# A change to a kernel

A Trainium2 kernel in raw Bass. Each change is traced through the code before it is run; then its result is given, and at the end why.

## The inputs

From the reference program:

~~~python
D_MODEL = 1024
BATCH = 1
SEQ = 256
DEPTH = 4
GRID_W = 64
CTX_LEN = 256
N_MIXERS = 3
EPS = 1e-6
NEG_INF = -1e30
ROPE_BASE = 10000.0
ADA_STD = 0.02
A_HEADS = 16
A_KV_HEADS = 4
A_HEAD_DIM = 64
A_WINDOW = 128
A_BLOCK = 128
A_WIDTH = A_HEADS * A_HEAD_DIM
A_KV_WIDTH = A_KV_HEADS * A_HEAD_DIM
A_IN = 2 * A_WIDTH + 2 * A_KV_WIDTH
B_HEADS = 8
B_NOPE = 128
B_ROPE = 64
B_VDIM = 128
B_Q_RANK = 256
B_KV_RANK = 128
B_BLOCK = 128
B_WIDTH = B_HEADS * B_VDIM
B_IN = B_Q_RANK + B_KV_RANK + B_ROPE + B_WIDTH
C_HEADS = 4
C_QK_DIM = 128
C_V_DIM = 256
C_QK_WIDTH = C_HEADS * C_QK_DIM
C_WIDTH = C_HEADS * C_V_DIM
C_CONV = 5
C_CHUNK = 128
C_IN = 2 * C_QK_WIDTH + 3 * C_WIDTH + 4 * C_HEADS
F_BIAS = 3.0
DEPTH_2 = 1
ATTN_HEADS = 8
ATTN_HD = 64
ATTN_WIDTH = ATTN_HEADS * ATTN_HD
DILATED_PATTERNS = ((128, 1), (512, 4), (2048, 16))
ATTN_BLOCK = 128
DN_HEADS = 4
DN_KD = 128
DN_VD = 128
DN_QK_WIDTH = DN_HEADS * DN_KD
DN_V_WIDTH = DN_HEADS * DN_VD
CONV_K = 4
DN_CHUNK = 64
def setup_inputs(seed=0):
    out = dict(first_inputs(seed))
    for name, value in second_inputs(seed + 1).items():
        if name != "x":
            out[name + "_2"] = value
    return out
def setup_inputs(seed=0):
    import zlib
    import numpy as np
    out = dict(_drawn_inputs(seed))
    spreads = {}
    factors = {'l0_sink': 8.0,
     'l1_g_qa': 3.266,
     'l3_sink': 8.0,
     'norm1_w_2': 4.444,
     'dt_bias_2': 4.01,
     'dn_norm_w_2': 7.798,
     'b_router_2': 64.0,
     'b1_2': 64.0,
     'b2_2': 64.0,
     'norm2_w_2': 8.0}
    for name, (base, spread) in spreads.items():
        noise = np.random.default_rng([zlib.crc32(name.encode()), seed]).standard_normal(out[name].shape)
        drawn = base * np.exp(spread * noise) if base else spread * noise
        out[name] = jnp.asarray(drawn.astype(out[name].dtype))
    for name, factor in factors.items():
        out[name] = (out[name] * factor).astype(out[name].dtype)
    return out
~~~

## The kernel

This version passes the check below. Parts that the changes do not touch are left out, as marked.

~~~python
from contextlib import ExitStack
import concourse.bass as bass
from concourse import mybir
F32 = mybir.dt.float32
I32 = mybir.dt.int32
U32 = mybir.dt.uint32
ALU = mybir.AluOpType
ACT = mybir.ActivationFunctionType
AX = mybir.AxisListType.X
P = 128
D = 1024
KT = D // P
LAT = 256
CTX = 256
TOK = LAT + CTX
TT = TOK // P
CH = 512
SLOTS = 3
EPS = 1e-6
NEG = -1e30
class Signal:
    def __init__(self, sem):
        self.sem, self.base = sem, 0
    def at(self, n):
        return self.base + n
    def passed(self, n):
        self.base += n
class Chain:
    def __init__(self, sem):
        self.sem, self.n = sem, 0
    def add(self, ins):
        self.n += 1
        return ins.then_inc(self.sem, 1)
    def link(self, eng, ins):
        self.add(ins)
        eng.wait_ge(self.sem, self.n)
class WeightStream:
    def __init__(self, slots, landed, used):
        self.slots, self.landed, self.used = slots, landed, used
        self.chunks, self.first, self.issued = [], {}, 0
    def add(self, name, w, cuts=None):
        self.first[name] = len(self.chunks)
        rows, cols = w.shape
        kt = rows // P
        cuts = cuts or [*range(0, cols, CH * KT // kt), cols]
        for a, b in zip(cuts, cuts[1:]):
            self.chunks.append((w[:, a:b].rearrange("(k p) n -> p k n", p=P), kt))
# ... lines 48 to 51 left out
    def load_until(self, sp, end):
        while self.issued < min(len(self.chunks), end + SLOTS):
            n = self.issued
            if n >= SLOTS:
                sp.wait_ge(self.used.sem, n - SLOTS + 1)
            sp.dma_start(self.view(n), self.chunks[n][0]).then_inc(self.landed[n % SLOTS].sem, 16)
            self.issued += 1
    def wait(self, pe, n):
        pe.wait_ge(self.landed[n % SLOTS].sem, 16 * (n // SLOTS + 1))
def constant_tables():
    import numpy as np
    p = np.arange(P)
    t = np.arange(LAT)
# ... lines 65 to 72 stand in the diff
    swap[p[0::2], p[1::2]] = 1.0
    tabs["swap"] = swap
    inv = np.float32(10000.0) ** (-np.arange(16, dtype=np.float32) / np.float32(16))
    ang = np.concatenate([(t // 64).astype(np.float32)[:, None] * inv, (t % 64).astype(np.float32)[:, None] * inv], -1)
    tabs["cos"] = np.cos(ang).T[(p % 64) // 2]
# ... lines 78 to 92 left out
    for b in (1, 2, 4, 8, 16, 32, 64):
        low = ((r // b) % 2 == 1) & (c // b == r // b - 1)
# ... lines 95 to 101 left out
    at, n = {}, 0
    for k, v in tabs.items():
        at[k] = (n, n + v.shape[1])
        n += v.shape[1]
    return np.concatenate([np.asarray(v, np.float32) for v in tabs.values()], 1), at
VECTOR_ROWS = [
# ... lines 108 to 115 left out
def layers_and_experts_kernel(nc, t, consts_at, out):
    ctx = ExitStack()
    with ctx:
        def sb(name, shape, dt=F32):
            return ctx.enter_context(nc.sbuf_tensor(name, shape, dt))
# ... lines 121 to 123 left out
        HT = sb("HT", [P, KT, TOK])
        RING_N = SLOTS * KT * CH
        ARENA_N = 22656
        BIG = sb("BIG", [P, RING_N + ARENA_N])
        PW = sb("PW", [P, 4096])
        n_const = consts_at["partition"][1]
# ... lines 130 to 136 stand in the diff
        RSTD, RMS = PW[:, 0:TOK], PW[:, TOK:2 * TOK]
        SM = sb("SM", [P, 720])
        ST = sb("ST", [P, 64])
        ring = BIG[:, 0:RING_N].rearrange("p (s n) -> p s n", s=SLOTS)
        class Arena:
            def __init__(self, at=0):
                self.at = at
            def take(self, *shape):
                n = 1
                for s in shape:
                    n *= s
                v = BIG[:, RING_N + self.at:RING_N + self.at + n]
                self.at += n
                assert self.at <= ARENA_N, self.at
                names = "abcd"[:len(shape)]
                return v.rearrange(f"p ({' '.join(names)}) -> p {' '.join(names)}",
                                   **dict(zip(names, shape))) if len(shape) > 1 else v
        YT = BIG[:, RING_N:RING_N + KT * TOK].rearrange("p (k t) -> p k t", k=KT)
        SQ = BIG[:, RING_N + KT * TOK:RING_N + 2 * KT * TOK].rearrange("p (k t) -> p k t", k=KT)
        PS = ctx.enter_context(nc.psum_tensor("PS", [P, 8, 512], F32))
        def const(name):
            a, b = consts_at[name]
            return CONST[:, a:b]
        ident, ones = const("ident"), const("ones")
# ... lines 161 to 163 left out
        for r, rows in enumerate(VECTOR_ROWS):
# ... lines 165 to 168 left out
        def col(name):
            r, a, b = col_at[name]
            return COLS[:, r, a:b]
# ... lines 172 to 176 left out
            return BC[:, bc_at[name][0]:bc_at[name][1]]
        landed = [sem(f"chunk_landed{i}") for i in range(SLOTS)]
# ... lines 179 to 189 stand in the diff
                ws.add("l1_w_uq", t["l1_w_uq"])
                ws.add("l1_w_ukv", t["l1_w_ukv"])
            if i == 0:
                ws.add("l0_w_ada_gate", t[ADA[0]][:, 2 * D:])
# ... lines 194 to 197 left out
        for part in (slice(3584, 3592), slice(0, 1536), slice(3072, 3584)):
            ws.add("w_in_2_rest", t["w_in_2"][:, part])
        ws.add("w_out_2", t["w_out_2"])
        ws.first["end"] = len(ws.chunks)
        def modulation_chunks(l, a, b, name=None):
            return [(l, c, ws.first[name or ADA[l]] + c - (a if name else 0)) for c in range(a, b)]
        BESIDE = {0: modulation_chunks(0, 4, 6, "l0_w_ada_gate") + [x for l in (1, 2, 3) for x in modulation_chunks(l, 0, 6)],
                  3: modulation_chunks(4, 0, 12)}
# ... lines 206 to 212 stand in the diff
        S = {n: sem(n) for n in names}
        def at(name, n):
            return S[name].sem, S[name].at(n)
        def tile_signals(ends):
            said, n = [], 0
            for chunk in ends:
                n += chunk is None
# ... lines 220 to 266 stand in the diff
        def square(act, k, tok, sq):
            nc.scalar.activation(sq[:, k, tok], XT[:, k, tok], ACT.Square).then_inc(S["squares_ready"].sem, 1)
        def sum_squares(pe, tok, sums, sq):
            for k in range(KT):
                pe.wait_ge(*at("squares_ready", k + 1))
                ins = nc.tensor.matmul(sums, ones, sq[:, k, tok], start=(k == 0), stop=(k == KT - 1))
            ins.then_inc(S["square_sum_ready"].sem, 1)
        def add_squares(pool, tok):
            for k in range(1, KT):
                pool.wait_ge(*at("squares_ready", k + 1))
# ... lines 277 to 279 left out
            ins.then_inc(S["squares_added"].sem, 1)
        def sum_added(pe, tok, sums):
            pe.wait_ge(*at("squares_added", 1))
            nc.tensor.matmul(sums, ones, SQ[:, 0, tok], start=True, stop=True).then_inc(S["square_sum_ready"].sem, 1)
        def root(act, sums, tok, nth=0):
            act.wait_ge(*at("square_sum_ready", nth + 1))
            nc.scalar.activation(RMS[:, tok], sums, ACT.Sqrt, bias=const("eps"), scale=1.0 / D).then_inc(S["rms_ready"].sem, 1)
        def inverse(dve, tok, nth=0):
            dve.wait_ge(*at("rms_ready", nth + 1))
            dve_chain.link(dve, nc.vector.reciprocal(RSTD[:, tok], RMS[:, tok]))
        def residual(dve, tok):
# ... lines 291 to 302 stand in the diff
                act.wait_ge(*at("normed_ready", nth * KT + k + 1))
                nc.scalar.activation(HT[:, k, tok], HT[:, k, tok], ACT.Identity, bias=modulation(l)[:, 3 * KT * part + k, s:s + 1],
                                     scale=GAIN[:, k, s:s + 1]).then_inc(S["h_ready"].sem, 1)
        def norm_vector(dve, l, g_pre, streams, part=0):
            norm_gain(dve, l, g_pre, streams, part)
            for tok in (LATENT, CONTEXT)[:streams]:
                norm_rows(dve, tok)
        def norm_scalar(act, l, streams, part=0):
            for s, tok in enumerate((LATENT, CONTEXT)[:streams]):
                modulate_rows(act, l, s, tok, nth=s, part=part)
# ... lines 313 to 324 left out
        def first_tiles(pe, pending, tiles, product):
            if pending:
                nc.tensor.matmul(PS[:, 6, 0:LAT], ones, SQ[:, 0, CONTEXT], start=True, stop=True).then_inc(
                    S["square_sum_ready"].sem, 1)
            for s, tok in enumerate((LATENT, CONTEXT)):
                for j, streams, done in tiles:
                    if pending and tok is LATENT and j == 3:
                        sum_added(pe, CONTEXT, PS[:, 7, 0:LAT])
                    if s < streams:
                        for k in range(KT):
                            if not pending:
                                pe.wait_ge(*at("h_ready", s * KT + k + 1))
                            elif tok is CONTEXT:
                                pe.wait_ge(*at("h_ready", k + 1))
                            ins = product(j, k, tok)
                        if s == streams - 1:
                            ins.then_inc(done[0], 1)
        def norm_passed(streams, pending=False):
            S["normed_ready"].passed(KT if pending else KT * streams)
            S["h_ready"].passed(KT if pending else KT * streams)
            if pending:
                S["residual_ready"].passed(KT)
                S["squares_ready"].passed(KT)
                S["squares_added"].passed(1)
                S["square_sum_ready"].passed(2)
                S["rms_ready"].passed(2)
# ... lines 351 to 404 stand in the diff
                    dve.wait_ge(*at("transposed", k + 1))
                    nc.vector.tensor_copy(XT[:, k, :], PS[:, k % 6, :]).then_inc(S["transposed_taken"].sem, 1)
                inverse(dve, ALL)
                dve.wait_ge(*at("cond_ready", 1))
                for j in range(len(mods.job)):
                    mods.take(dve, j)
# ... lines 411 to 417 stand in the diff
            S[n].passed(1)
        S["squares_ready"].passed(KT)
        mods.passed()
        def project_out(l, ot, streams):
            first = ws.first[f"l{l}_w_out"]
            tiles = [(s, m) for s in range(streams) for m in range(KT)]
            done, n_plain = tile_signals([first + m // 4 if s == streams - 1 and m % 4 == 3 else None for s, m in tiles])
            beside = streams == 2
            with nc.Block() as block:
# ... lines 427 to 434 left out
                def _(pe):
                    def sum_tiles():
                        pe.wait_ge(*at("c_ready", 1))
                        nc.tensor.matmul(PS[:, 4, 0:LAT], ones, SQ[:, 0, LATENT], start=True, stop=True).then_inc(
                            S["square_sum_ready"].sem, 1)
# ... lines 440 to 457 left out
                def _(act):
                    def squares():
                        for k in range(KT):
                            act.wait_ge(*at("residual_ready", k + 1))
                            square(act, k, LATENT, SQ)
                    act.wait_ge(*at("b_ready", 1))
                    for j, (s, m) in enumerate(tiles):
                        act.wait_ge(*done[j])
                        tok = slice(s * LAT, (s + 1) * LAT)
# ... lines 467 to 482 left out
                def _(dve):
                    def sum_tiles(s):
                        tok = slice(s * LAT, (s + 1) * LAT)
# ... lines 486 to 490 left out
                        ins.then_inc(S["c_ready"].sem, 1)
# ... lines 492 to 515 left out
        def rope_mix(x, n):
            nc.tensor.matmul(PS[:, 4 + n % 2, 0:LAT], const("swap"), x[:, 0:LAT], start=True, stop=True).then_inc(
                S["rope_mixed"].sem, 1)
        def rope_turn(dve, x, n, tmp):
            dve.wait_ge(*at("rope_mixed", n + 1))
            nc.vector.tensor_tensor(tmp, PS[:, 4 + n % 2, 0:LAT], const("sin"), ALU.mult).then_inc(S["rope_taken"].sem, 1)
# ... lines 522 to 524 left out
        def attention(units, scale, score, value, mask_of, sink, gate, together=True, mods=None, parts=1):
            probs = PW[:, 0:2048].rearrange("p (b h k) -> p b h k", b=2, h=2)
            turned = PW[:, 2048:4096].rearrange("p (b h k) -> p b h k", b=2, h=2)
# ... lines 528 to 532 left out
            N = len(units)
            def cols(u):
# ... lines 535 to 543 stand in the diff
                    ws.load_until(sp, mods.end if mods else ws.done)
                @block.tensor
                def _(pe):
# ... lines 547 to 554 left out
                    def turn(i):
                        for h in range(2):
                            pe.wait_ge(*at("probs_ready", 2 * i + h + 1))
                            if i >= 1:
                                pe.wait_ge(*at("turned_copied", 2 * i + h - 1))
                            for j, kt in enumerate(units[i][2]):
                                ins = nc.tensor.transpose(PS[:, 4 + h, j * P:(j + 1) * P],
                                                          probs[:, i % 2, h, kt * P:(kt + 1) * P], ident)
                            ins.then_inc(S["probs_turned"].sem, 1)
                    def mix(i):
                        pe.wait_ge(*at("turned_copied", 2 * i + 2))
                        if i >= (1 if mods else 2):
                            pe.wait_ge(*at("heads_taken", i if mods else i - 1))
# ... lines 568 to 571 left out
                        for j, h in order:
                            lhs, place = value(units[i], h, kts[j])
                            ins = nc.tensor.matmul(place(heads_at(i)), lhs, turned[:, i % 2, h, j * P:(j + 1) * P],
# ... lines 575 to 582 stand in the diff
                        if i + 2 < N:
                            scores(i + 2)
                        modulate(i, 0)
                        turn(i)
# ... lines 587 to 591 left out
                def _(act):
                    def exps(i):
# ... lines 594 to 597 left out
                        for h in range(2):
                            nc.scalar.activation(probs[:, i % 2, h, a:b], PS[:, 2 * (i % 2) + h, a:b], ACT.Exp,
                                                 bias=nm[:, i % 2, h:h + 1], scale=scale,
                                                 accum_out=den[:, i % 2, h:h + 1]).then_inc(S["scores_used"].sem, 1)
                            if sink is not None:
                                head = 2 * units[i][0] + h
                                nc.scalar.activation(es[:, i % 2, h:h + 1], sink[:, head:head + 1], ACT.Exp,
                                                     bias=nm[:, i % 2, h:h + 1]).then_inc(S["exp_ready"].sem, 1)
                    def copies(i):
                        n = len(units[i][2]) * P
                        if i >= 2:
                            act.wait_ge(*at("heads_ready", i - 1))
                        for h in range(2):
# ... lines 611 to 618 stand in the diff
                        if i + 1 < N:
                            exps(i + 1)
# ... lines 621 to 624 left out
                def _(dve):
# ... lines 626 to 656 left out
                    def gates(i):
                        dve.wait_ge(*at("heads_ready", i + 1))
                        o, z, src = gate(units[i], heads_at(i))
                        if z is None:
                            nc.vector.tensor_copy(o, src).then_inc(S["heads_taken"].sem, 1)
# ... lines 662 to 669 stand in the diff
                    for i in range(N):
                        normalise(i)
                        modulate(i, 0)
                        if i + 2 < N:
# ... lines 674 to 683 left out
        def window_layer(i, need_ctx):
            w_in = f"l{i}_w_in"
            first = ws.first[w_in]
            a = Arena()
            qt, kt_, zt = a.take(8, TOK), a.take(2, TOK), a.take(8, TOK)
# ... lines 689 to 702 stand in the diff
                def _(sp):
                    ws.load_until(sp, first + 5)
# ... lines 705 to 709 left out
                def _(pe):
# ... lines 711 to 714 left out
                            pe.wait_ge(*at("rope_taken", n - 1))
                        rope_mix((qt if kind == "q" else kt_)[:, m, :], n)
# ... lines 717 to 724 stand in the diff
                                ws.wait(pe, first + c)
                            w = ws.view(first + c)
                            pe.wait_ge(*at("tile_taken", j - 3))
                            if j == 8:
                                pe.wait_ge(*at("h_ready", KT if pending else 2 * KT))
                            for k in range(KT):
                                if kind == "v":
                                    ops = HT[:, k, m * P:(m + 1) * P], w[:, k, x:x + tok]
                                else:
                                    ops = w[:, k, x:x + P], HT[:, k, 0:tok]
                                ins = nc.tensor.matmul(PS[:, j % 4, 0:tok], *ops, start=(k == 0), stop=(k == KT - 1))
                            ins.then_inc(done[j][0], 1)
                        if 1 <= j <= len(roped):
# ... lines 738 to 747 stand in the diff
                        nc.scalar.activation(dst, PS[:, j % 4, 0:tok], ACT.Silu if kind == "z" else ACT.Copy).then_inc(
                            S["tile_taken"].sem, 1)
                @block.vector
                def _(dve):
# ... lines 752 to 758 stand in the diff
                        rope_turn(dve, (qt if kind == "q" else kt_)[:, m, :], n, tmp)
                    for h in range(4):
# ... lines 761 to 767 stand in the diff
            S["rope_taken"].passed(len(roped))
            ws.done = first + 5
            def score(h, u, k, out, part):
                half = slice(64 * h, 64 * h + 64)
# ... lines 772 to 785 left out
        def latent_layer():
# ... lines 787 to 794 left out
            tiles = [("low", m, c_in) for m in range(3)] + [("kpe", 0, c_in)]
# ... lines 796 to 798 left out
            last = [j + 1 == len(tiles) or tiles[j + 1][2] != x[2] for j, x in enumerate(tiles)]
            done, n_plain = tile_signals([x[2] if e else None for x, e in zip(tiles, last)])
            roped = [j for j, x in enumerate(tiles) if x[0] in ("kpe", "qr")]
            with nc.Block() as block:
# ... lines 803 to 809 left out
                def _(pe):
# ... lines 811 to 822 left out
                    def latent_or_context(j, k, t):
                        w = ws.view(c_in)
                        if tiles[j][0] == "low":
# ... lines 826 to 935 left out
        def memory_layer():
            H, DV = 4, 256
# ... lines 938 to 952 left out
            def take(*shape):
                n = 1
                for x in shape:
                    n *= x
                v = SM[:, small[0]:small[0] + n]
                small[0] += n
                names = "abcd"[:len(shape)]
                return v if len(shape) == 1 else v.rearrange(f"p ({' '.join(names)}) -> p {' '.join(names)}",
                                                             **dict(zip(names, shape)))
# ... lines 962 to 1057 left out
                        nc.vector.tensor_scalar(qk[:, m, :], qk[:, m, :], P ** -0.5, None, ALU.mult).then_inc(S["c_ready"].sem, 1)
# ... lines 1059 to 1092 left out
                    nc.tensor.matmul(PS[:, 0, 32:64], ones, f, start=True, stop=True).then_inc(S["c_ready"].sem, 1)
# ... lines 1094 to 1258 left out
                                S["c_ready"].sem, 1)
# ... lines 1260 to 1379 left out
                                    S["squares_ready"].sem, 1)
# ... lines 1381 to 1411 left out
        def hybrid_mixer():
            H = 4
# ... lines 1414 to 1422 left out
            def take(*shape):
                n = 1
                for x in shape:
                    n *= x
                v = SM[:, small[0]:small[0] + n]
                small[0] += n
                names = "abcd"[:len(shape)]
                return v if len(shape) == 1 else v.rearrange(f"p ({' '.join(names)}) -> p {' '.join(names)}",
                                                             **dict(zip(names, shape)))
# ... lines 1432 to 1487 left out
                                S["square_sum_ready"].sem, 1)
# ... lines 1489 to 1513 left out
                                nc.scalar.activation(sq8[:, k, :], qkv[:, k, :], ACT.Square).then_inc(S["squares_ready"].sem, 1)
# ... lines 1515 to 1555 left out
                    nc.vector.scalar_tensor_tensor(t1, x1, -1.0, x1, ALU.mult, ALU.max).then_inc(S["c_ready"].sem, 1)
# ... lines 1557 to 1591 left out
                    ins.then_inc(S["c_ready"].sem, 1)
# ... lines 1593 to 1720 left out
                            nc.scalar.copy(y[:, 4 * n:4 * n + 4, :], bank4(n)).then_inc(S["c_ready"].sem, 1)
# ... lines 1722 to 1772 left out
                    nc.scalar.copy(s_, bank4(0)).then_inc(S["c_ready"].sem, 1)
# ... lines 1774 to 1779 left out
                            S["squares_ready"].sem, 1)
# ... lines 1781 to 1855 left out
        def routed_experts():
            E, K, SLOT, F = 32, 4, 64, 1024
            MAX_BLOCKS = LAT * K // SLOT + E
# ... lines 1859 to 1861 left out
            def take(buf, at, *shape):
                n = 1
                for x in shape:
                    n *= x
                v = buf[:, at[0]:at[0] + n]
                at[0] += n
                names = "abcd"[:len(shape)]
                return v if len(shape) == 1 else v.rearrange(f"p ({' '.join(names)}) -> p {' '.join(names)}",
                                                             **dict(zip(names, shape)))
# ... lines 1871 to 1908 left out
            used = ctx.enter_context(nc.semaphore("expert_chunk_used"))
# ... lines 1910 to 1945 left out
                    ins.then_inc(S["c_ready"].sem, 1)
# ... lines 1947 to 1959 left out
                    nc.tensor.matmul(PS[:, 5, E:2 * E], const("before"), sel[:, 0, :], start=True, stop=True)
                    nc.tensor.matmul(PS[:, 5, 2 * E:3 * E], const("before"), sel[:, 1, :], start=True, stop=False)
# ... lines 1962 to 1967 left out
                    def link(ins):
                        dve_chain.link(dve, ins)
# ... lines 1970 to 2155 left out
                    def link(ins):
                        dve_chain.link(dve, ins)
# ... lines 2158 to 2209 left out
                    def activation(i):
                        dve.wait_ge(used, i * 12 + 8)
                        nc.vector.tensor_scalar(gate_, PS[:, 4, :], 7.0, None, ALU.min).then_inc(loop["gate_clipped"], 1)
                        nc.vector.tensor_scalar(up, PS[:, 5, :], 7.0, -7.0, ALU.min, ALU.max).then_inc(steps, 1)
                        dve.wait_ge(steps, i * 8 + 5)
                        dve.wait_ge(loop["gate_clipped"], i + 1)
                        nc.vector.scalar_tensor_tensor(up, up, 1.0, gate_, ALU.add, ALU.mult).then_inc(steps, 1)
                        dve.wait_ge(steps, i * 8 + 6)
                        dve.wait_ge(loop["sigmoid_ready"], i + 1)
                        nc.vector.tensor_tensor(act_, up, sig, ALU.mult).then_inc(loop["act_ready"], 1)
# ... lines 2220 to 2282 left out
_OUTS = [((1, 256, 1024), "float32")]
# ... lines 2284 to 2295 left out
    rows = [_np.concatenate([inputs[name].reshape(k, P) for name, k in r]) for r in VECTOR_ROWS]
# ... lines 2297 to 2304 left out
    table, at = constant_tables()
    give("consts", table)
    shape, dtype = _OUTS[0]
# ... lines 2308 to 2311 left out
~~~

## The check

Each version is built for the chip and then run in the instruction-level simulator with its race detector on. The run must end, and the outputs must be finite and agree with the reference within bounds. A version can fail by a data race, a semaphore race, a deadlock, NaN or inf, wrong values, a read of memory that it has not written, or a refusal by the build. The simulator fills memory that was never written with NaN and refuses most reads of bytes that still belong to an earlier tile.

## Change 1, to the kernel above

~~~diff
--- before.py
+++ after.py
@@ -65,8 +65,7 @@
     tabs = {}
     tabs["ident"] = np.eye(P)
     tabs["ones"] = np.ones((P, P))
-    pick = [(h, s) for h in range(2) for s in range(2)] + [(h, 2) for h in range(2)]
-    tabs["streams"] = np.stack([(p % 32 == s) & (p // 32 % 2 == h) for h, s in pick], 1)
+    tabs["halves"] = np.stack([(p % 32 == r) & (p // 32 % 2 == h) for h in range(2) for r in range(30)], 1)
     tabs["eps"] = np.full((P, 1), EPS)
     swap = np.zeros((P, P))
     swap[p[1::2], p[0::2]] = -1.0
@@ -130,7 +129,7 @@
         CONST = sb("CONST", [P, n_const])
         COLS = sb("COLS", [P, 3, P])
         BC = sb("BC", [P, sum(n for _, n in BROADCAST)])
-        COND = sb("COND", [P, KT, 32])
+        COND = sb("COND", [P, KT, 59])
         MOD = sb("MOD", [P, 5, 48])
         GAIN = sb("GAIN", [P, KT, 2])
         GATE = sb("GATE", [P, KT, 2])
@@ -179,11 +178,15 @@
         chunk_used = sem("chunk_used")
         ws = WeightStream(ring, landed, chunk_used)
         ADA = ["l0_w_ada", "l1_w_ada", "l2_w_ada", "l3_w_ada", "w_ada_2"]
-        ws.add(ADA[0], t[ADA[0]][:, 0:2 * D])
+        for c in (0, 2, 1, 3):
+            ws.add(f"l0_w_ada_{c}", t[ADA[0]][:, c * CH:(c + 1) * CH])
         for i in range(4):
             if i == 2:
                 for name, part in (("l2_w_in", slice(0, 3072)), ("l2_w_gates", slice(4096, 4112)), ("l2_w_z", slice(3072, 4096))):
                     ws.add(name, t["l2_w_in"][:, part])
+            elif i == 0:
+                ws.add("l0_w_in", t["l0_w_in"][:, CH:])
+                ws.first["l0_w_in"] -= 1
             else:
                 ws.add(f"l{i}_w_in", t[f"l{i}_w_in"], [0, 448, 960, 1472] if i == 1 else None)
             if i == 1:
@@ -206,7 +209,7 @@
         dve_chain = Chain(ctx.enter_context(nc.semaphore("dve_chain")))
         act_chain = Chain(ctx.enter_context(nc.semaphore("act_chain")))
         pool_chain = Chain(ctx.enter_context(nc.semaphore("pool_chain")))
-        names = ("vectors_loaded tokens_loaded consts_loaded late_loaded transposed transposed_taken cond_ready squares_ready squares_added "
+        names = ("vectors_loaded first_loaded tokens_loaded consts_loaded late_loaded transposed transposed_taken cond_ready squares_ready squares_added "
                  "square_sum_ready rms_ready inverse_ready rstd_ready scaled_ready tile_ready tile_taken rope_mixed rope_taken "
                  "scores_ready max_ready exp_ready scores_used probs_ready probs_turned turned_copied heads_ready "
                  "heads_taken rows_copied columns_ready columns_taken h_ready normed_ready residual_ready a_ready b_ready c_ready d_ready e_ready f_ready g_ready i_ready j_ready k_ready").split()
@@ -220,47 +223,67 @@
                 said.append(at("tile_ready", n) if chunk is None else (chunk_used.sem, chunk + 1))
             return said, n
         class Modulations:
-            def __init__(self, job, rows, bank):
-                self.job, self.rows, self.bank = job, rows, bank
+            def __init__(self, job, rows, bank, batch):
+                self.job, self.rows, self.bank, self.batch = job, rows, bank, batch
                 self.end = job[-1][2] + 1
+                self.batches = -(-len(job) // batch)
+            def last(self, b):
+                return min(len(self.job), (b + 1) * self.batch) - 1
+            def half(self, b):
+                return PS[:, self.bank, b % 2 * 256:b % 2 * 256 + 256]
             def turned(self, j):
-                n = 1 if self.job[j][0] == 4 else 2
-                return PS[:, self.bank, 0:4 * n].rearrange("p (q h s) -> p h q s", h=2, s=n)
+                b, m = j // self.batch, j % self.batch
+                s = slice(2, 3) if self.job[j][0] == 4 else slice(0, 2)
+                return self.half(b)[:, 0:12 * self.batch].rearrange("p (q h m s) -> p q h m s", q=2, h=2, m=self.batch)[:, :, :, m, s]
             def multiply(self, pe, j):
-                chunk = self.job[j][2]
+                chunk, b, m = self.job[j][2], j // self.batch, j % self.batch
                 ws.wait(pe, chunk)
-                if j >= 1:
-                    pe.wait_ge(*at("columns_taken", j))
+                if m == 0 and b >= 2:
+                    pe.wait_ge(*at("columns_taken", self.last(b - 2) + 1))
                 w = ws.view(chunk)
                 for k in range(KT):
                     for half in range(2):
                         g = 32 * (k % 2 * 2 + half)
-                        ins = nc.tensor.matmul(PS[g:g + 32, self.bank, 0:256], COND[:, k, :], w[:, k, half * 256:half * 256 + 256],
-                                               start=(k < 2), stop=(k >= KT - 2), tile_position=(0, g))
+                        ins = nc.tensor.matmul(self.half(b)[g:g + 32, :], COND[:, k, 27 - 3 * m:59 - 3 * m],
+                                               w[:, k, half * 256:half * 256 + 256], start=(m == 0 and k < 2),
+                                               stop=(j == self.last(b) and k >= KT - 2), tile_position=(0, g))
                 ins.then_inc(chunk_used.sem, 1)
-            def copy(self, act, j):
-                act.wait_ge(chunk_used.sem, self.job[j][2] + 1)
-                if j >= 1:
-                    act.wait_ge(*at("columns_ready", j))
-                nc.scalar.copy(self.rows, PS[:, self.bank, 0:256]).then_inc(S["rows_copied"].sem, 1)
-            def turn(self, pe, j):
-                pe.wait_ge(*at("rows_copied", j + 1))
-                which = const("streams")[:, 4:6] if self.job[j][0] == 4 else const("streams")[:, 0:4]
-                n = which.shape[1]
+            def copy(self, act, b):
+                act.wait_ge(chunk_used.sem, self.job[self.last(b)][2] + 1)
+                if b >= 1:
+                    act.wait_ge(*at("columns_ready", b))
+                nc.scalar.copy(self.rows, self.half(b)).then_inc(S["rows_copied"].sem, 1)
+            def turn(self, pe, b):
+                pe.wait_ge(*at("rows_copied", b + 1))
+                which = const("halves").rearrange("p (h r) -> p h r", h=2)[:, :, 0:3 * self.batch]
+                n = 6 * self.batch
                 for q in range(2):
-                    ins = nc.tensor.matmul(PS[:, self.bank, q * n:(q + 1) * n], self.rows[:, q * P:(q + 1) * P], which, start=True, stop=True)
+                    ins = nc.tensor.matmul(self.half(b)[:, q * n:(q + 1) * n].rearrange("p (h r) -> p h r", h=2),
+                                           self.rows[:, q * P:(q + 1) * P], which, start=True, stop=True)
                 ins.then_inc(S["columns_ready"].sem, 1)
             def take(self, dve, j):
                 l, c, _ = self.job[j]
-                dve.wait_ge(*at("columns_ready", j + 1))
+                dve.wait_ge(*at("columns_ready", j // self.batch + 1))
                 bias = col("b_ada_2" if l == 4 else f"l{l}_b_ada")[:, 4 * c:4 * c + 4]
-                nc.vector.tensor_tensor(modulation(l)[:, 4 * c:4 * c + 4, :].rearrange("p (h q) s -> p h q s", h=2), self.turned(j),
-                                        bias.rearrange("p (h q) -> p h q", h=2).unsqueeze(3).to_broadcast([P, 2, 2, 1 if l == 4 else 2]),
+                nc.vector.tensor_tensor(modulation(l)[:, 4 * c:4 * c + 4, :].rearrange("p (h q) s -> p q h s", h=2), self.turned(j),
+                                        bias.rearrange("p (h q) -> p q h", h=2).unsqueeze(3).to_broadcast([P, 2, 2, 1 if l == 4 else 2]),
                                         ALU.add).then_inc(
                     S["columns_taken"].sem, 1)
+            def steps(self, slots):
+                at_slot = [[] for _ in range(slots)]
+                for j in range(len(self.job)):
+                    x = j * (slots - 8) // len(self.job)
+                    at_slot[x].append(("multiply", j))
+                    b = j // self.batch
+                    if j == self.last(b):
+                        at_slot[x + 2].append(("copy", b))
+                        at_slot[x + 3].append(("turn", b))
+                        for n in range(b * self.batch, j + 1):
+                            at_slot[x + 4 + (n - b * self.batch) // 3].append(("take", n))
+                return at_slot
             def passed(self):
-                for n in ("rows_copied", "columns_ready", "columns_taken"):
-                    S[n].passed(len(self.job))
+                for n, k in (("rows_copied", self.batches), ("columns_ready", self.batches), ("columns_taken", len(self.job))):
+                    S[n].passed(k)
         def modulation(l):
             return MOD[:, l, :].rearrange("p (m s) -> p m s", s=1 if l == 4 else 2)
         LATENT, CONTEXT, ALL = slice(0, LAT), slice(LAT, TOK), slice(0, TOK)
@@ -291,12 +314,13 @@
             for k in range(KT):
                 dve_chain.link(dve, nc.vector.tensor_tensor(YT[:, k, tok], YT[:, k, tok], RSTD[:, tok], ALU.mult))
                 nc.vector.tensor_tensor(XT[:, k, tok], YT[:, k, tok], XT[:, k, tok], ALU.add).then_inc(S["residual_ready"].sem, 1)
-        def norm_gain(dve, l, g_pre, streams, part=0):
+        def norm_gain(dve, l, g_pre, streams, part=0, a=0, b=KT):
             m = modulation(l)[:, 3 * KT * part:, :]
-            dve_chain.link(dve, nc.vector.scalar_tensor_tensor(GAIN[:, :, 0:streams], m[:, KT:2 * KT, :], 1.0,
-                                                               col(g_pre).unsqueeze(2).to_broadcast([P, KT, streams]), ALU.add, ALU.mult))
-        def norm_rows(dve, tok):
-            for k in range(KT):
+            dve_chain.link(dve, nc.vector.scalar_tensor_tensor(GAIN[:, a:b, 0:streams], m[:, KT + a:KT + b, :], 1.0,
+                                                               col(g_pre)[:, a:b].unsqueeze(2).to_broadcast([P, b - a, streams]),
+                                                               ALU.add, ALU.mult))
+        def norm_rows(dve, tok, rows=range(KT)):
+            for k in rows:
                 nc.vector.tensor_tensor(HT[:, k, tok], XT[:, k, tok], RSTD[:, tok], ALU.mult).then_inc(S["normed_ready"].sem, 1)
         def modulate_rows(act, l, s, tok, nth=0, part=0, rows=range(KT)):
             for k in rows:
@@ -351,54 +375,67 @@
         arena = Arena()
         tok0, _, vec_rows = arena.take(TT, D), arena.take(KT * TOK), arena.take(3, P)
         early = consts_at["eps"][1]
-        mods = Modulations(modulation_chunks(0, 0, 4), arena.take(256), 7)
+        low, high = ([(0, c, ws.first[f"l0_w_ada_{c}"]) for c in cs] for cs in ((0, 2), (1, 3)))
+        mods = Modulations(low, arena.take(256), 7, 2)
+        w_first = BIG[:, RING_N + ARENA_N - KT * CH:].rearrange("p (k n) -> p k n", k=KT)
         with nc.Block() as block:
             @block.sync
             def _(sp):
-                sp.dma_start(vec_rows, t["vector_rows"].rearrange("r p n -> p r n")).then_inc(S["vectors_loaded"].sem, 16)
                 sp.dma_start(CONST[:, 0:early], t["consts"][:, 0:early]).then_inc(S["consts_loaded"].sem, 16)
                 sp.dma_start(tok0[:, 0:2, :], t["x"].rearrange("o (a p) d -> p (o a) d", p=P)).then_inc(S["tokens_loaded"].sem, 16)
                 sp.dma_start(tok0[:, 2:4, :], t["ctx"].rearrange("o (a p) d -> p (o a) d", p=P)).then_inc(S["tokens_loaded"].sem, 16)
+                sp.dma_start(vec_rows, t["vector_rows"].rearrange("r p n -> p r n")).then_inc(S["vectors_loaded"].sem, 16)
+                ws.load_until(sp, 2 - SLOTS)
+                sp.dma_start(w_first, t["l0_w_in"][:, 0:CH].rearrange("(k p) n -> p k n", p=P)).then_inc(S["first_loaded"].sem, 16)
                 ws.load_until(sp, 1)
                 sp.dma_start(BC[:], t["broadcast_row"].partition_broadcast(P)).then_inc(S["late_loaded"].sem, 16)
                 sp.dma_start(CONST[:, early:], t["consts"][:, early:]).then_inc(S["late_loaded"].sem, 16)
-                ws.load_until(sp, mods.end)
             @block.gpsimd
             def _(pool):
                 nc.gpsimd.memset(COND[:], 0.0).then_inc(S["a_ready"].sem, 1)
             @block.tensor
             def _(pe):
+                def sum_row(k):
+                    pe.wait_ge(*at("squares_ready", k + 1))
+                    return nc.tensor.matmul(PS[:, 6, :], ones, SQ[:, k, :], start=(k == 0), stop=(k == KT - 1))
                 pe.wait_ge(*at("consts_loaded", 16))
-                pe.wait_ge(*at("vectors_loaded", 16))
-                for r in range(3):
-                    ins = nc.tensor.transpose(PS[:, 0, r * P:(r + 1) * P], vec_rows[:, r, :], ident)
-                ins.then_inc(S["c_ready"].sem, 1)
                 pe.wait_ge(*at("tokens_loaded", 32))
                 for k in range(KT):
-                    if k == 0 or k >= 6:
-                        pe.wait_ge(*at("transposed_taken", k - 5) if k else at("cond_ready", 1))
+                    if k >= 6:
+                        pe.wait_ge(*at("transposed_taken", k - 5))
                     for a in range(TT):
                         ins = nc.tensor.transpose(PS[:, k % 6, a * P:(a + 1) * P], tok0[:, a, k * P:(k + 1) * P], ident)
                     ins.then_inc(S["transposed"].sem, 1)
-                sum_squares(pe, ALL, PS[:, 6, :], SQ)
+                    if k == 1:
+                        pe.wait_ge(*at("vectors_loaded", 16))
+                        for r in range(3):
+                            ins = nc.tensor.transpose(PS[:, 7, r * P:(r + 1) * P], vec_rows[:, r, :], ident)
+                        ins.then_inc(S["c_ready"].sem, 1)
+                    if k >= 3:
+                        sum_row(k - 3)
+                for k in range(KT - 3, KT):
+                    ins = sum_row(k)
+                ins.then_inc(S["square_sum_ready"].sem, 1)
+                pe.wait_ge(*at("cond_ready", 1))
                 for j in range(len(mods.job)):
                     mods.multiply(pe, j)
-                    mods.turn(pe, j)
-                pe.wait_ge(*at("late_loaded", 32))
+                mods.turn(pe, 0)
             @block.scalar
             def _(act):
+                def squares(rows):
+                    for k in rows:
+                        act.wait_ge(*at("transposed_taken", k + 1))
+                        square(act, k, ALL, SQ)
+                squares(range(2))
                 act.wait_ge(*at("c_ready", 1))
-                act_chain.link(act, nc.scalar.copy(COLS[:], PS[:, 0, 0:3 * P].rearrange("p (r n) -> p r n", r=3)))
+                act_chain.link(act, nc.scalar.copy(COLS[:], PS[:, 7, 0:3 * P].rearrange("p (r n) -> p r n", r=3)))
+                squares(range(2, KT))
                 act.wait_ge(*at("a_ready", 1))
                 for n, name in enumerate(("c", "c_ctx", "c_2")):
-                    ins = nc.scalar.activation(COND[:, :, n], col(name), ACT.Silu)
+                    ins = nc.scalar.activation(COND[:, :, 27 + n], col(name), ACT.Silu)
                 ins.then_inc(S["cond_ready"].sem, 1)
-                for k in range(KT):
-                    act.wait_ge(*at("transposed_taken", k + 1))
-                    square(act, k, ALL, SQ)
                 root(act, PS[:, 6, :], ALL)
-                for j in range(len(mods.job)):
-                    mods.copy(act, j)
+                mods.copy(act, 0)
             @block.vector
             def _(dve):
                 for k in range(KT):
@@ -411,7 +448,6 @@
         S["consts_loaded"].passed(16)
         S["tokens_loaded"].passed(32)
         S["vectors_loaded"].passed(16)
-        S["late_loaded"].passed(32)
         S["transposed"].passed(KT)
         S["transposed_taken"].passed(KT)
         for n in ("cond_ready", "a_ready", "c_ready", "square_sum_ready", "rms_ready"):
@@ -535,9 +571,7 @@
                 return u[2][0] * P, (u[2][-1] + 1) * P
             def heads_at(i):
                 return PS[:, 6 if mods else 6 + i % 2, :]
-            def beside(i, late):
-                n, x = 2 * len(mods.job) if mods else 0, 2 * i + late
-                return [(y % 2, y // 2) for y in range(x * n // (2 * N), (x + 1) * n // (2 * N))]
+            steps = mods.steps(2 * N) if mods else [[]] * (2 * N)
             with nc.Block() as block:
                 @block.sync
                 def _(sp):
@@ -575,8 +609,11 @@
                                                    start=(j == 0), stop=(j == len(kts) - 1))
                         ins.then_inc(S["heads_ready"].sem, 1)
                     def modulate(i, late):
-                        for half, j in beside(i, late):
-                            (mods.turn if half else mods.multiply)(pe, j)
+                        for step, j in steps[2 * i + late]:
+                            if step == "multiply":
+                                mods.multiply(pe, j)
+                            if step == "turn":
+                                mods.turn(pe, j)
                     scores(0)
                     scores(1)
                     for i in range(N):
@@ -611,8 +648,8 @@
                             act.wait_ge(*at("probs_turned", 2 * i + h + 1))
                             nc.scalar.copy(turned[:, i % 2, h, 0:n], PS[:, 4 + h, 0:n]).then_inc(S["turned_copied"].sem, 1)
                     def modulate(i, late):
-                        for half, j in beside(i, late):
-                            if not half:
+                        for step, j in steps[2 * i + late]:
+                            if step == "copy":
                                 mods.copy(act, j)
                     exps(0)
                     for i in range(N):
@@ -662,8 +699,8 @@
                         else:
                             nc.vector.tensor_tensor(o, src, z, ALU.mult).then_inc(S["heads_taken"].sem, 1)
                     def modulate(i, late):
-                        for half, j in beside(i, late):
-                            if half:
+                        for step, j in steps[2 * i + late]:
+                            if step == "take":
                                 mods.take(dve, j)
                     maxima(0)
                     maxima(1)
@@ -689,14 +726,16 @@
             keys = a.take(4, TOK)
             v = a.take(TT, 256)
             tmp = a.take(LAT)
-            mods = Modulations(BESIDE[i], a.take(256), 7)
+            mods = Modulations(BESIDE[i], a.take(256), 7, 10 if i == 0 else 6)
+            mods_high = Modulations(high, mods.rows, 7, 2)
             qtok = TOK if need_ctx else LAT
             pending = i > 0
+            ahead = 0 if pending else 1
             tiles = [("q", m, m // 4, m % 4 * P, qtok) for m in range(8)]
             tiles += [("k", m, 2, m * P, TOK) for m in range(2)] + [("v", m, 2, 256, 256) for m in range(TT)]
             tiles += [("z", m, 3 + m // 4, m % 4 * P, qtok) for m in range(8)]
             last = [j + 1 == len(tiles) or tiles[j + 1][2] != x[2] for j, x in enumerate(tiles)]
-            done, n_plain = tile_signals([first + x[2] if e else None for x, e in zip(tiles, last)])
+            done, n_plain = tile_signals([first + x[2] if e and x[2] >= ahead else None for x, e in zip(tiles, last)])
             roped = [j for j, x in enumerate(tiles) if x[0] in "qk"]
             with nc.Block() as block:
                 @block.sync
@@ -717,8 +756,27 @@
                     def latent_or_context(j, k, t):
                         return nc.tensor.matmul(PS[:, j, t], ws.view(first)[:, k, j * P:(j + 1) * P], HT[:, k, t], start=(k == 0),
                                                 stop=(k == KT - 1))
-                    ws.wait(pe, first)
-                    first_tiles(pe, pending, [(j, qtok // LAT, done[j]) for j in range(4)], latent_or_context)
+                    def half_tile(j, rows):
+                        for k in rows:
+                            pe.wait_ge(*at("h_ready", 2 * k + 2))
+                            ins = nc.tensor.matmul(PS[:, j, :], w_first[:, k, j * P:(j + 1) * P], HT[:, k, :], start=(k == 0),
+                                                   stop=(k == KT - 1))
+                        return ins
+                    if pending:
+                        ws.wait(pe, first)
+                        first_tiles(pe, pending, [(j, qtok // LAT, done[j]) for j in range(4)], latent_or_context)
+                    else:
+                        pe.wait_ge(*at("first_loaded", 16))
+                        for j in range(3):
+                            half_tile(j, range(4))
+                        mods_high.multiply(pe, 0)
+                        mods_high.multiply(pe, 1)
+                        half_tile(3, range(2))
+                        mods_high.turn(pe, 0)
+                        half_tile(3, range(2, 4))
+                        for j in range(4):
+                            half_tile(j, range(4, KT)).then_inc(done[j][0], 1)
+                        pe.wait_ge(*at("late_loaded", 32))
                     for j, (kind, m, c, x, tok) in enumerate(tiles):
                         if j >= 4:
                             if tiles[j - 1][2] != c:
@@ -738,10 +796,16 @@
                             rope(j - 1)
                 @block.scalar
                 def _(act):
+                    def rows_scalar(act, rows):
+                        for k in rows:
+                            for s, tok in enumerate((LATENT, CONTEXT)):
+                                modulate_rows(act, i, s, tok, rows=[k])
                     if pending:
                         context_scalar(act, i)
                     else:
-                        norm_scalar(act, i, 2)
+                        rows_scalar(act, range(4))
+                        mods_high.copy(act, 0)
+                        rows_scalar(act, range(4, KT))
                     for j, (kind, m, c, x, tok) in enumerate(tiles):
                         act.wait_ge(*done[j])
                         dst = {"q": qt, "k": kt_, "v": v, "z": zt}[kind][:, m, 0:tok]
@@ -752,7 +816,14 @@
                     if pending:
                         context_vector(dve)
                     else:
-                        norm_vector(dve, i, f"l{i}_g_pre", 2)
+                        norm_gain(dve, i, f"l{i}_g_pre", 2, a=0, b=4)
+                        norm_rows(dve, ALL, range(4))
+                        mods_high.take(dve, 0)
+                        mods_high.take(dve, 1)
+                        dve.wait_ge(*at("columns_taken", 2))
+                        norm_gain(dve, i, f"l{i}_g_pre", 2, a=4, b=KT)
+                        norm_rows(dve, ALL, range(4, KT))
+                        dve.wait_ge(*at("late_loaded", 32))
                     for n, j in enumerate(roped):
                         kind, m, _, _, _ = tiles[j]
                         dve.wait_ge(*at("tile_taken", j + 1))
@@ -761,7 +832,14 @@
                         src = kt_[64 * (h % 2):64 * (h % 2) + 64, h // 2, :]
                         dve_chain.add(nc.vector.tensor_copy(keys[0:64, h, :], src))
                         dve_chain.add(nc.vector.tensor_copy(keys[64:128, h, :], src))
-            norm_passed(2, pending)
+            if pending:
+                norm_passed(2, pending)
+            else:
+                S["normed_ready"].passed(KT)
+                S["h_ready"].passed(2 * KT)
+                S["late_loaded"].passed(32)
+                S["first_loaded"].passed(16)
+                mods_high.passed()
             S["tile_ready"].passed(n_plain)
             S["tile_taken"].passed(len(tiles))
             S["rope_mixed"].passed(len(roped))
~~~

### Trace

1. Hunks in order.
   - Table `streams` (6 columns) becomes `halves` (60). `COND` goes from 32 to 59 columns per k.
   - The `l0_w_ada` chunks are added in the order 0, 2, 1, 3. `l0_w_in` loses its first 512 columns and its `first` drops by 1.
   - New semaphore `first_loaded`.
   - `Modulations` is batched: two 256-column halves of one PSUM bank, and a `steps` schedule.
   - `norm_gain` and `norm_rows` take row ranges.
   - First block: new load order, `w_first` at the arena's end, vector rows in bank 7, square sums interleaved, two chunks modulated.
   - Attention: `beside` becomes `steps`.
   - Window layer: batches of 10 or 6, `mods_high`, `half_tile`, late loads awaited here, new `passed` counts.

2. Chunk numbers. Chunks 0..3 hold ada columns 0, 2, 1, 3, so `low` = (0→0),(2→1) and `high` = (1→2),(3→3). The rest of `l0_w_in` is chunks 4..7, and `first` = 4-1 = 3, so `first + 1` = 4 is right and `first + 5` = 8 is the end. `chunk_used` rises in the order 0, 1 (first block), 2, 3 (`mods_high`), then 4..7. `load_until(sp, 2 - SLOTS)` gives end+3 = 2 and loads chunks 0 and 1. `load_until(sp, 1)` loads 2, and 3 after `chunk_used` >= 1, which the first multiply supplies. This closes.

3. Does `w_first` overlap live arena? It occupies 22656-4096 = 18560 onward. The first block takes 4096+4096+384+256 = 8832. The window layer takes 4096+1024+4096+2048+1024+256+256 = 12800. There is no overlap, and PE waits `first_loaded` 16 before reading. The SBUF growth is 54 + 8·27 = 270 floats, about 1 KiB; the full total cannot be formed because `BC` and part of the constants are left out.

4. First block, can it stall? PE transposes k = 0 and 1, then `vec_rows` into bank 7 and `c_ready`. ACT does squares 0 and 1 (needing `transposed_taken` 1, 2 from DVE), then copies COLS. At k=3 PE needs `squares_ready` 1, at k=6 `transposed_taken` 1, at the tail `squares_ready` 8. None waits on a later PE instruction. `cond_ready` follows the linked COLS copy, so bank 7 is free before `multiply`. It closes.

5. Batched arithmetic. The conditions sit in COND columns 27..29. The window `27 - 3 * m:59 - 3 * m` puts stream n on row 3m+n of each 32-row quadrant and zeros on the other rows. For m=9 it is columns 0..31, rows 27..29. `halves` picks r = 3m+s with p//32%2 == half, summing the two k parities. `turn` writes q·6·batch + h·3·batch + r, and `turned` reads `(q h m s)` with s of 3. For batch 10 that is 120 columns of 256. The indices agree.

6. Window layer 0. DVE: gain rows 0..3 need MOD columns 8..11, and ACT's bias for those rows needs columns 0..3; these are ada columns 2 and 0 (chunks 1 and 0), taken in the first block. `norm_rows(dve, ALL, range(4))` gives `normed_ready` 4; ACT gives `h_ready` 8, then `mods_high.copy`. PE runs half tiles 0..2 on rows 0..3, multiplies chunks 2 and 3, then `turn`. DVE takes both, waits `columns_taken` 2, then rows 4..7. `half_tile` k=7 waits `h_ready` 16. The counts passed are 8 and 16. Tiles 0..3 use `tile_ready` 1..4, since `x[2] >= ahead` is false for them. PE and DVE wait `late_loaded` 32 before rope. No cycle.

7. Layer 0's attention with 20 jobs and batch 10. One head pair per unit and 128 query rows give 8·4 = 32 units, an inference because the `units` lines are left out. Then slots = 64 and x = j·56//20. Job 9 falls at 25, copy(0) at 27, turn(0) at 28; job 10 at 28, appended after the turn; job 11 at 30; takes at 29..32. `multiply` waits for `columns_taken` only under `if m == 0 and b >= 2:`, so job 10 (b=1) has no `columns_taken` wait.

8. Is `take` of batch 0 ordered against `multiply` of batch 1? `take` waits `columns_ready` 1, signalled by turn(0). PE goes straight on to multiply(10), writing `PS[g:g+32, 7, 256:512]` over all four quadrants, while DVE reads `PS[:, 7, 0:120]`. The bytes differ, but bank and partitions are the same. The Trainium skill's PSUM page says that a TensorE write and a VectorE read in one bank and quadrant collide even at disjoint columns. It asks for semaphore ordering by bank. The old line `pe.wait_ge(*at("columns_taken", j))` gave exactly that and is gone. Do attention's own waits order them? `heads_taken` and `scores_used` hold PE only by units. Multiply(10) directly follows turn(0) in the same slot, and take(0) needs only that turn, so no wait stands between them in either direction. Sixteen 256-column matmuls against those takes make a real overlap likely. The suspicion stands.

9. A second question in the same bank: do the accumulation bits survive? `turn` uses `start=True` over all partitions of bank 7. The PSUM page says that this clears the bits of the whole 2 KiB bank on the quadrants written, the other half included. In layer 0, with 64 slots, turn(0) precedes multiply(10) in slot 28, so nothing is open. In window layer 3 there are 12 jobs of batch 6. If that layer has only latent queries (`need_ctx` false; the call is left out), N = 16, slots = 32 and x = 2j. Job 5 is at 10, turn(0) at 13, job 6 at 12, job 7 at 14.

10. Followed through: multiply(6) opens half 1 at slot 12; turn(0) clears its bits at slot 13; multiply(7) has `start=False` and overwrites at its first matmul on each quadrant. Job 6's rows become zero, so MOD for that chunk keeps only the bias. On a chip that would be finite wrong values, by the PSUM page. There, copy(0) on ACT at slot 12 is also unordered with multiply(6) in the same bank.

11. Other new places. `copy` for b>=1 waits `columns_ready` b, which protects `rows`. `steps` puts the last take at x+4+3 = x+7 with x at most slots-9, inside the list. The `take` operand has a partition dim and three free dims with one PSUM input, so it is legal. These close.

12. Weighing. The unordered same-bank access of PE and DVE in layer 0's attention comes first: bank 7 holds both halves, and the removed `columns_taken` wait was the only order. The cleared accumulation bits of layer 3 come later and depend on its unit count. If bank sharing went unreported, those cleared bits could still give wrong values on a chip. The forecast is a PSUM bank conflict, reported as a race.

Verdict before the run: it fails with a data race (chance of passing: 9 in 100).

### Result

The version failed with a data race.

~~~text
PsumBankConflict: PSUM bank conflict (core 0): DVE READ(PS) and the earlier PE WRITE(PS) both use PSUM bank 7, partitions 0-31, and nothing orders them: the earlier instruction is PE instruction #748 and engine DVE is only synchronized with PE instructions through #741.
Prior Instruction I-1366 :  PE Matmult out=[dt.float32@PS_set+3840:[[4096, 32], [1, 256]]] in=[dt.float32@BIG_set+5120:[[34944, 128], [1, 256]], dt.float32@COND_set+142:[[472, 128], [1, 32]]] start_tensor_calc=False stop_tensor_calc=False tile_size=(128, 32) tile_position=(0, 0) 
Current Instruction I-2455 : DVE TensorTensor wait:S[columns_ready]>=3 out=[dt.float32@MOD_set+32:[[240, 128], [2, 2], [4, 2], [1, 2]]] in=[dt.float32@PS_set+3584:[[4096, 128], [30, 4], [1, 2]], dt.float32@COLS_set+16:[[384, 128], [1, 2], [2, 2], [0, 2]]] op=AluOpType.add  update:S[columns_taken]++1
~~~

## Trying a fix

Step 8 found it: DVE reads half 0 (`PS_set+3584`) for job 0, while PE writes half 1 (`PS_set+3840`). `COND_set+142` is 2·59+24, so m=1, job 11. PE must wait for the previous batch's takes, and `steps` must place them earlier, which also mends step 10's overlap.

~~~diff
--- before.py
+++ after.py
@@ -239,6 +239,6 @@
                 chunk, b, m = self.job[j][2], j // self.batch, j % self.batch
                 ws.wait(pe, chunk)
-                if m == 0 and b >= 2:
-                    pe.wait_ge(*at("columns_taken", self.last(b - 2) + 1))
+                if m == 0 and b >= 1:
+                    pe.wait_ge(*at("columns_taken", self.last(b - 1) + 1))
                 w = ws.view(chunk)
                 for k in range(KT):
@@ -273,5 +273,5 @@
                 at_slot = [[] for _ in range(slots)]
                 for j in range(len(self.job)):
-                    x = j * (slots - 8) // len(self.job)
+                    x = 8 * (j // self.batch) + j * (slots - 8 * self.batches) // len(self.job)
                     at_slot[x].append(("multiply", j))
                     b = j // self.batch
~~~

The wait puts copy, turn and takes of one batch before the next batch's first write, so bank 7 and its bits have one user. With 64 slots, job 9 falls at 21, its batch's last take at 28, job 10 at 32. With 32 slots these are job 5 at 6, take at 11, job 6 at 16. Every last take fits. The new wait could deadlock if left-out lines order slots unexpectedly, or a later fault may show; both seem unlikely. Chance of passing: 86 in 100.

The patched version passed the check.

The run confirms that the wait and the new slots clear the race and stall nothing; it was not run on a chip. The patch cures the fault and gives up the change's overlap of one batch's evacuation with the next batch's matmuls, so the two column halves no longer serve it. Neither hunk was tested alone. The forecast's 64 and 32 slots rest on left-out lines. The other printed `Modulations` have one batch each and need no mending.

## Why change 1 failed

The deciding rule, from the Trainium skill's PSUM page, is that two engines must be ordered by bank and quadrant, not by bytes. It measured collisions at disjoint columns, mostly with wrong data read, so a chip could give wrong results if the two overlap in time. Before the change, each multiply after the first of its list waited `at("columns_taken", j)`.

The trace in hindsight. The forecast was right, and step 8 decided it. It paired the take with multiply(10), while the message names a matmul of the next job. #748 is the fifth matmul of that job, and each multiply issues sixteen and signals only on its last, so #741, seven before, probably lies at or after the end of job 10. Then DVE's other waits had ordered job 10 before the take, and step 8's "no wait stands between them" was wrong for that pair, though right for job 11. The batch of 10 in step 7 is confirmed; its 32 units were an inference from left-out lines. Step 12's "was the only order" is too wide for the same reason: it holds for job 11 but not for job 10. The cleared accumulation bits and the copy race of steps 9 and 10 rest on a left-out call, and no run showed them. The patched version has neither, since the next batch's first multiply waits for the previous batch's last take, which follows its copy and its turn.

To carry over. When a change splits one PSUM bank into column halves to overlap two batches, check that any two of TensorE, VectorE and ScalarE that access the bank in a common quadrant are ordered, whichever half each uses and whether it reads or writes, because the PSUM rule goes by bank and quadrant.
